# A change to a kernel

A Trainium2 kernel in raw Bass. Each change is traced through the code before it is run; then its result is given, and at the end why.

## The inputs

From the reference program:

~~~python
D_MODEL = 1024
BATCH = 1
SEQ = 256
DEPTH = 2
HEAD_DIM = 64
MIX_WIDTH = D_MODEL
MOBA_HEADS = 6
MLSTM_HEADS = 4
SWA_Q_HEADS = 6
SWA_KV_HEADS = 2
MOBA_WIDTH = MOBA_HEADS * HEAD_DIM
MLSTM_WIDTH = MLSTM_HEADS * HEAD_DIM
SWA_Q_WIDTH = SWA_Q_HEADS * HEAD_DIM
SWA_KV_WIDTH = SWA_KV_HEADS * HEAD_DIM
MOBA_BLOCK = 256
MOBA_TOPK = 3
MOBA_Q_CHUNK = 64
MLSTM_CHUNK = 64
CONV_WIDTH = 4
SWA_WINDOW = 128
ROPE_THETA = 10000.0
D_FF = 4 * D_MODEL
NORM_EPS = 1e-6
IN_SPLITS = (MOBA_WIDTH, MOBA_WIDTH, MOBA_WIDTH, SWA_Q_WIDTH, SWA_KV_WIDTH, SWA_KV_WIDTH, 2 * MLSTM_WIDTH, MLSTM_WIDTH, MLSTM_WIDTH, MLSTM_HEADS, MLSTM_HEADS)
IN_WIDTH = sum(IN_SPLITS)
GRID_W = 64
NA_HEADS = 8
NA_HEAD_DIM = 64
NA_WIN_ROWS = 8
NA_WIN_COLS = 16
NA_QCOL_BLOCK = NA_WIN_COLS
NA_KCOL_BLOCK = 2 * NA_WIN_COLS
SW_HEADS = 8
SW_KV_HEADS = 2
SW_HEAD_DIM = 64
SW_WINDOW = 128
SW_BLOCK = 128
REL_BUCKETS = 32
REL_MAX_DIST = 128
D_FF_2 = 2816
N_BRANCHES = 2
EPS = 1e-6
NEG = -1e30
def setup_inputs(seed=0):
    out = dict(first_inputs(seed))
    for name, value in second_inputs(seed + 1).items():
        if name != "x":
            out[name + "_2"] = value
    return out
def setup_inputs(seed=0):
    import zlib
    import numpy as np
    out = dict(_drawn_inputs(seed))
    spreads = {}
    factors = {'conv_b': 4.1,
     'igate_b': 8.0,
     'mlstm_norm': 4.509,
     'moba_q_norm': 8.0,
     'moba_k_norm': 8.0,
     'swa_q_norm': 8.0,
     'swa_k_norm': 8.0,
     'swa_sinks': 3.648,
     'ffn1_norm_2': 4.041,
     'mix_norm_2': 4.414,
     'b_gate_2': 8.0,
     'na_q_norm_2': 8.0,
     'na_k_norm_2': 8.0,
     'na_rpb_2': 8.0,
     'sw_q_norm_2': 8.0,
     'sw_k_norm_2': 8.0,
     'sw_sink_2': 8.0,
     't5_rel_table_2': 8.0,
     'ffn2_norm_2': 4.126}
    for name, (base, spread) in spreads.items():
        noise = np.random.default_rng([zlib.crc32(name.encode()), seed]).standard_normal(out[name].shape)
        drawn = base * np.exp(spread * noise) if base else spread * noise
        out[name] = __import__('jax').numpy.asarray(drawn.astype(out[name].dtype))
    for name, factor in factors.items():
        out[name] = (out[name] * factor).astype(out[name].dtype)
    return out
~~~

## The kernel

This version passes the check below. Parts that the changes do not touch are left out, as marked.

~~~python
from contextlib import ExitStack
import numpy as np
import concourse.bass as bass
from concourse import mybir
from concourse.alu_op_type import AluOpType as ALU
F32 = mybir.dt.float32
F32R = mybir.dt.float32r
ACT = mybir.ActivationFunctionType
X = mybir.AxisListType.X
P = 128
S = 256
T = S // P
D = 1024
DC = D // P
DEPTH = 2
HD = 64
# ... lines 17 to 21 left out
MOBA, LSTM, SWA, SWA_KV = 6, 4, 6, 2
# ... lines 23 to 29 left out
ZXI, ZXF, ZLQ, ZQK, ZSQ, ZXV, ZXO, ZMV, ZSV = (sum(WIDTH1[m] for m in ORDER1[:ORDER1.index(n)])
                                               for n in ("xi", "xf", "lq", "mq", "sq", "xv", "xo", "mv", "sv"))
QK1 = 2 * MOBA + SWA + SWA_KV
GRID_W = 64
GRID_H = S // GRID_W
NA, SW, SW_KV = 8, 8, 2
# ... lines 36 to 38 left out
BUCKETS, MAX_DIST = 32, 128
# ... lines 40 to 54 left out
RAW, RING = 3, 4
PROBS = 4
GROUP = 512
C_LN1, C_LN2, C_CONV, C_CONVB, C_IB, C_FB, C1 = 0, 8, 16, 32, 36, 37, 38
C2_FFN1, C2_MIX, C2_FFN2, C2_BG, C2_GAIN, C2 = 0, 8, 16, 24, 40, 44
R_GAIN, R_MN, R_SINK, R1 = 0, 256, 512, 518
# ... lines 61 to 69 left out
OUT_HALF = DC // 2
# ... lines 71 to 114 left out
        self.unit = 0
# ... lines 116 to 121 left out
        before = self.release.get(bank)
        self.release[bank] = released_by
        return n, before
    def mark(self, name, n=1):
        self.marks[name] = self.marks.get(name, 0) + n
        return self.marks[name]
    def at(self, name):
        return self.marks.get(name, 0)
def build(nc, a, out):
    ctx = ExitStack()
    with ctx:
        at = [-(-nc.sbuf_base // 64) * 64]
        def sb(name, shape, dt=F32, offset=None):
# ... lines 135 to 157 left out
        t5_tab = sb("t5_tab", [BUCKETS + 1, SW])
# ... lines 159 to 163 left out
        prow1 = sb("prow1", [P, DEPTH, R1])
        prow2 = sb("prow2", [P, DEPTH, SW])
# ... lines 166 to 169 left out
        rstd_h = sb("rstd_h", [P, 64])
# ... lines 171 to 174 left out
        esum = sb("esum", [P, PROBS, T])
        esink = sb("esink", [P, PROBS, T])
        tot = sb("tot", [P, PROBS, T])
        rinv = sb("rinv", [P, PROBS, T])
# ... lines 179 to 185 left out
        def over(name, shape, dt=F32):
# ... lines 187 to 189 left out
        z1 = over("z1", [P, T, IN1])
        qk = over("qk", [P, T, QK1 * HD])
# ... lines 192 to 199 left out
        t5_rel = sb("t5_rel", [SW, REL], offset=o[0])
        lstm_h = over("lstm_h", [P, T, LSTM * HD])
        assert o[0] <= hidden1
        qk_b = [sb("qk_b0", [P, T, 2 * MOBA * HD], offset=hk1_at),
# ... lines 204 to 206 left out
        lstm_q = sb("lstm_q", [P, T, LSTM * HD], offset=xT_at)
# ... lines 208 to 223 left out
        ones = over("ones", [LSTM, S])
        g_row = over("g_row", [LSTM, 2, S])
        g_u = over("g_u", [LSTM, S])
        assert o[0] <= t5_bias0 + 4 * T * SW * S
# ... lines 228 to 242 left out
        probT1 = sb("prob_t1", [P, PROBS, GROUP], offset=scr0 + 4096)
        mixed = [sb(f"mixed{i}", [P, 2, S], offset=scr0 + 2048 * i) for i in range(2)]
        summed = [sb(f"summed{i}", [P, S], offset=scr0 + 4096 + 1024 * i) for i in range(2)]
        prob = [work[:, i * GROUP:(i + 1) * GROUP] for i in range(PROBS)]
        acc = [ctx.enter_context(nc.psum_tensor(f"acc{i}", [P, GROUP], F32)) for i in range(4)]
        sc = [ctx.enter_context(nc.psum_tensor(f"sc{i}", [P, GROUP], F32)) for i in range(2)]
        tp = [ctx.enter_context(nc.psum_tensor(f"tp{i}", [P, GROUP], F32)) for i in range(2)]
        t5_dram = nc.dram_tensor("t5_by_distance", [SW, REL], F32).ap()
        t5_skew = nc.dram_tensor("t5_skew", [P, T, SW, S], F32).ap()
        na_skew = nc.dram_tensor("na_skew", [DEPTH, P, T, NA, S], F32).ap()
        slab_in = [sem(f"slab_in{i}") for i in range(RAW)]
        names = """x_in base_in const_in na_skewed0 na_skewed1 t5_row t5_out t5_turned t5_in bias_in stored
            unit_hi unit_lo units_used act_chain dve_chain
            tp_full0 tp_full1 acc_full0 acc_full1 acc_full2 acc_full3 sc_full0 sc_full1
            x_new a_hi a_lo sq_ready sq_added ms_ready rstd_ready diag_ready rbc_ready
            part_ready sum_ready pre_ready hid_hi hid_lo gate_ready silu_ready gated_ready
            z_act z_dve zg_ready gain_ready
# ... lines 260 to 266 stand in the diff
        acc_full = [s[f"acc_full{i}"] for i in range(4)]
        na_skewed = [s["na_skewed0"], s["na_skewed1"]]
        sc_full = [s["sc_full0"], s["sc_full1"]]
        act_chain, dve_chain = s["act_chain"], s["dve_chain"]
        LAYER1 = dict(z_act=2 * len(G1), qsq_ready=2, qms_ready=3, qrs_ready=3, tables_ready=1, rope_a_ready=2,
                      rope_b_ready=2, rope_sum=2, qk_ready=2, conv_seen=2, gates_seen=1, gate_abs=1, gate_ln=1,
# ... lines 273 to 279 stand in the diff
                      summed_ready=DC, merged_hi=DC, merged_lo=DC, bias_in=16)
        def wait(eng, what):
            if what is not None:
                eng.wait_ge(what[0], what[1])
        def value(b, name, n):
            return s[name], b.at(name) + n
        def tick(eng, b, chain, ins):
            ins.then_inc(chain, 1)
            eng.wait_ge(chain, b.mark("chain"))
# ... lines 289 to 291 left out
        def act_split(act, b, to):
            while b.made < min(to, len(PLAN)):
                u = b.made
                n, j = width_of(u), u // 2
                if u % 2 == 0:
                    act.wait_ge(slab_in[j % RAW], (j // RAW + 1) * 16)
                if u >= RING:
                    act.wait_ge(s["units_used"], u - RING + 1)
                nc.scalar.activation(w_hi[u % RING][:, 0:n], raw[j % RAW][:, (u % 2) * HALF:(u % 2) * HALF + n],
                                     ACT.Copy).then_inc(s["unit_hi"], 1)
                b.made += 1
        def dve_split(dve, b, to):
            while b.made < min(to, len(PLAN)):
                u = b.made
                n, j = width_of(u), u // 2
                dve.wait_ge(s["unit_hi"], u + 1)
                nc.vector.tensor_tensor(w_lo[u % RING][:, 0:n], raw[j % RAW][:, (u % 2) * HALF:(u % 2) * HALF + n],
                                        w_hi[u % RING][:, 0:n].bitcast(F32), ALU.subtract).then_inc(s["unit_lo"], 1)
                b.made += 1
# ... lines 311 to 340 left out
        def act_chunk(act, b, to, gain, n):
            if b.at("x_new"):
                act.wait_ge(s["x_new"], b.at("x_new"))
# ... lines 344 to 360 left out
        def dve_square(dve, b, n):
# ... lines 362 to 367 left out
            nc.vector.tensor_tensor(sumsq[:, :], sumsq[:, :], sq[n % 2][:, :], ALU.add).then_inc(s["sq_added"], 1)
# ... lines 369 to 391 left out
        def dve_ms(dve, b):
            bank, n, _ = rsum_fill(b)
            dve.wait_ge(tp_full[bank], n)
            nc.vector.tensor_scalar(ms2[:, :], tp[bank][:, 0:2 * T].rearrange("p (t i) -> p t i", i=2)[:, :, 0], 1.0 / D,
                                    EPS, ALU.mult, ALU.add).then_inc(s["ms_ready"], 1)
# ... lines 397 to 402 left out
        def dve_diag(dve, b):
            dve.wait_ge(s["rstd_ready"], b.at("rsum"))
            for t in range(T):
                ins = nc.vector.tensor_scalar(diag[:, t, :], ident[:, :], rstd[:, t:t + 1], None, ALU.mult)
            ins.then_inc(s["diag_ready"], 1)
# ... lines 408 to 454 left out
        def dve_sum(dve, b, to, bank=None):
            bank = (b.mark("tile") - 1) % 4 if bank is None else bank
            n = b.mark("part")
            dve.wait_ge(s["part_ready"], n)
            nc.vector.tensor_tensor(to, acc[bank][:, S:2 * S], part[n % 2][:, :], ALU.add).then_inc(s["sum_ready"], 1)
        def dve_x(dve, b, scale, n):
            bank = (b.mark("tile") - 1) % 4
            dve.wait_ge(s["units_used"], b.unit)
            tick(dve, b, dve_chain, nc.vector.scalar_tensor_tensor(
                out=x[:, n, :], in0=acc[bank][:, 0:S], scalar=scale, in1=x[:, n, :], op0=ALU.mult, op1=ALU.add))
            nc.vector.scalar_tensor_tensor(out=x[:, n, :], in0=acc[bank][:, S:2 * S], scalar=scale, in1=x[:, n, :],
                                           op0=ALU.mult, op1=ALU.add).then_inc(s["x_new"], 1)
            b.mark("x_new")
        def dve_x_half(dve, b, n, units):
            bank = (b.mark("tile") - 1) % 4
            dve.wait_ge(s["units_used"], units)
            nc.vector.tensor_tensor(x[:, n, :], acc[bank][:, 0:S], x[:, n, :], ALU.add).then_inc(s["x_new"], 1)
            b.mark("x_new")
        def pe_tile_half(pe, b, src, released_by, need=None):
# ... lines 474 to 476 left out
            for c in range(DC):
                if need is not None:
# ... lines 479 to 481 left out
        def act_down(act, b, n_units, to, gain):
            for n in range(DC):
                b.unit += n_units
                b.mark("tile")
                b.mark("x_new")
                act_split(act, b, b.unit + RING - 1)
                if to is not None:
                    act_chunk(act, b, to, gain, n)
                    act_square(act, b, n)
        def dve_down(dve, b, n_units, scale, to, gain):
            for n in range(DC):
                b.unit += n_units
                dve_split(dve, b, b.unit + RING - 1)
                dve_x(dve, b, scale, n)
                if to is not None:
                    dve_next(dve, b, to, gain, n)
        X1, X2 = OUT_HALF // 2 + OUT_HALF + DC, 3 * DC
        X_DONE = DEPTH * (X1 + X2)
        blk = ctx.enter_context(nc.Block())
        BASE = (("pcol1", pcol1), ("ident", ident), ("neg_half", half), ("ones_m", ones_m))
        CONSTS = ((pcol2, "pcol2"), (onehot, "onehot"), (rope_c, "rope_c"), (rope_s, "rope_s"), (mask_m, "mask_m"),
                  (mask_s, "mask_s"), (pick, "pick"), (mask_n, "mask_n"), (ones, "ones"))
        n_const = len(CONSTS) + 4
        SKEWS = [(l, r) for l in range(DEPTH) for r in range(GRID_H)]
        SKEW_AT = {SLABS * (i + 1) // 24: lr for i, lr in enumerate(SKEWS)}
        @blk.sync
        def _(sp):
            sp.dma_start(x[:, :, :], a["x"]).then_inc(s["x_in"], 16)
            for name, dst in BASE:
# ... lines 511 to 522 stand in the diff
                    t, i = r // 2, r % 2
                    for kr in range(GRID_H):
                        row = (NA_ROWS - 1 - r + kr) * RPB_W + NA_COLS - 1
                        src = bass.AP(a["rpb"].tensor, l * (NA * RPB_H * RPB_W) + row,
                                      [[RPB_H * RPB_W, NA], [-1, GRID_W], [1, GRID_W]])
                        dst = na_skew[l, i * GRID_W:(i + 1) * GRID_W, t, :, kr * GRID_W:(kr + 1) * GRID_W]
# ... lines 529 to 534 stand in the diff
            sp.wait_ge(s["stored"], 16 * DC)
        RSUM1, BCAST1 = 1, 3
        G_K, G_MOBA, G_SWA, G_X, G_V = range(1, len(G1))
        TYPES1 = (((0, MOBA, 0), (MOBA, MOBA, 1)), ((0, SWA, 2), (SWA, SWA_KV, 3)))
        QK_HEADS = ((0, 2 * MOBA), (2 * MOBA, QK1))
        R1_AT = (0, T * 2 * MOBA, T * QK1)
        HALVES1 = (slice(0, P), slice(P, 3 * P))
        HEADS1 = []
        for i in range(LSTM):
            HEADS1.append(dict(lstm=True, q=i // 2, k=2 + i // 2, v=ZXV + i * HD, h=i))
        for i in range(MOBA):
            HEADS1.append(dict(lstm=False, q=i // 2, k=MOBA // 2 + i // 2, v=ZMV + i * HD, sink=None, chunk=i // 2,
                               mask=mask_m, n=i))
        for i, j in enumerate(SWA_ORDER):
            HEADS1.append(dict(lstm=False, q=MOBA + i // 2, k=MOBA + SWA // 2, v=ZSV + (i % 2) * HD, sink=j,
                               chunk=5 + i // 2, mask=mask_s, n=MOBA + i))
        N1 = len(HEADS1)
        SWA_TURN, Y_TURN = LSTM + 2, LSTM + MOBA
        HEADS2 = []
        for i in range(NA):
            HEADS2.append(dict(q=i // 2, k=i // 2, half=i % 2, v=ZVA + i * HD, sink=None, chunk=i // 2, bias=na_bias,
                               h=i))
        for i, j in enumerate(SW_ORDER):
            HEADS2.append(dict(q=4 + i // 2, k=4, half=i % 2, v=ZVS + (i % 2) * HD, sink=j, chunk=4 + i // 2,
# ... lines 559 to 561 left out
        def fills1(b, l):
# ... lines 563 to 571 left out
            for i in range(0, N1, 2):
# ... lines 573 to 580 left out
                if i == Y_TURN:
                    f["y"] = next_tp(b, value(b, "y_lo", 1))
            for i, hd in enumerate(HEADS1):
# ... lines 584 to 586 left out
        def outs1(b):
            f = {}
            _, before = b.fill(("acc", 0), value(b, "lstm_seen", 1))
# ... lines 590 to 612 left out
        def pe_pairs(pe, b, heads, after_scores, beside):
# ... lines 614 to 626 left out
            def turn(i):
                bank, k, before = fills[i]["tp"]
                wait(pe, value(b, "prob_ready", i + 1))
# ... lines 630 to 660 left out
        def dve_heads(dve, b, heads, beside):
# ... lines 662 to 665 left out
            def first(i):
# ... lines 667 to 672 left out
                for t in range(T):
                    start = HIGHEST if hd["sink"] is None else nsink[:, hd["sink"]:hd["sink"] + 1]
                    ins = nc.vector.tensor_tensor_reduce(prob[p][:, tiles[t]], sc[bank][:, tiles[t]],
                                                         hd["bias"][:, t, hd["h"], :], 1.0, start, ALU.add, ALU.min,
                                                         nmx[:, p, t:t + 1])
                ins.then_inc(s["score_seen"], 1)
            def second(i):
                hd, p = heads[i], i % PROBS
                wait(dve, value(b, "exp_done", i + 1))
                soft_scale(dve, b, hd, p, tiles).then_inc(s["prob_ready"], 1)
# ... lines 683 to 700 left out
        def soft_scale(dve, b, hd, p, tiles):
            total = esum
            if hd["sink"] is not None:
                tick(dve, b, dve_chain, nc.vector.tensor_tensor(tot[:, p, :], esum[:, p, :], esink[:, p, :], ALU.add))
                total = tot
            tick(dve, b, dve_chain, nc.vector.reciprocal(rinv[:, p, :], total[:, p, :]))
            for t in range(T):
                ins = nc.vector.tensor_scalar(prob[p][:, tiles[t]], prob[p][:, tiles[t]], rinv[:, p, t:t + 1], None,
                                              ALU.mult)
            return ins
        def soft_exp(hd, p, sinks, tiles):
            if hd["sink"] is not None:
                nc.scalar.activation(esink[:, p, :], nmx[:, p, :], ACT.Exp, bias=sinks[:, hd["sink"]:hd["sink"] + 1])
            for t in range(T):
                ins = nc.scalar.activation(prob[p][:, tiles[t]], prob[p][:, tiles[t]], ACT.Exp, scale=-1.0,
                                           bias=nmx[:, p, t:t + 1], accum_out=esum[:, p, t:t + 1])
            return ins
        def act_heads(act, b, heads, sinks, beside):
# ... lines 719 to 721 left out
            def exps(i):
                wait(act, value(b, "score_seen", i + 1))
                soft_exp(heads[i], i % PROBS, sinks, tiles).then_inc(s["exp_done"], 1)
# ... lines 725 to 745 left out
        def by_head(t):
            return t.rearrange("p t (h d) -> p t h d", d=HD)
# ... lines 748 to 762 left out
        def pe_layer1(pe, b, l):
# ... lines 764 to 814 left out
            def turn(i):
# ... lines 816 to 820 left out
                else:
                    wait(pe, value(b, "prob_ready", hd["n"] + 1))
# ... lines 823 to 857 left out
            for g, (c0, w) in enumerate(G1[:G_V]):
# ... lines 859 to 880 left out
                if g == G_K and l == 0:
                    pe.wait_ge(s["const_in"], 16 * n_const)
# ... lines 883 to 897 left out
            def out_chunk(c):
# ... lines 899 to 902 left out
                if c in (3, 4):
                    wait(pe, value(b, "y_lo", 1))
                else:
                    pe.wait_ge(s["pair_lo"], pair0 + (c + 1 if c < 3 else c - 1))
                for n in range(OUT_HALF):
                    mm = half_block(u, c % 2 * OUT_HALF + n, act_b, c, acc[2 + n // 2][:, n % 2 * S:(n % 2 + 1) * S],
                                    c == 0 and n % 2 == 0, c == DC - 1)
                    if c == DC - 1 and n == 1:
                        mm.then_inc(s["tile_done"], 1)
# ... lines 912 to 914 left out
            for i in range(0, N1, 2):
                turn(i)
                turn(i + 1)
                if i == 0:
                    scores(2)
                    wait(pe, value(b, "qk_ready", 1))
# ... lines 921 to 924 left out
                if i == SWA_TURN:
                    wait(pe, value(b, "qk_ready", 2))
# ... lines 927 to 936 left out
                if i == Y_TURN:
                    wait(pe, value(b, "y_ready", 1))
# ... lines 939 to 966 left out
                bank, before = tile_bank(b, (s["x_new"], b.mark("x_new")))
# ... lines 968 to 975 left out
        def act_layer1(act, b, l, next_gain):
# ... lines 977 to 983 left out
            def squares(k):
                h0, h1 = QK_HEADS[k]
# ... lines 986 to 995 left out
            def decay_exps(m):
                wait(act, value(b, "d_seen", m + 1))
                for t in range(T):
                    ins = nc.scalar.activation(w1[:, m, HALVES1[t]], w1[:, m, HALVES1[t]], ACT.Exp,
                                               bias=gcol[:, t, 0, m:m + 1], scale=-1.0)
                ins.then_inc(s["w_ready"], 1)
            for g, (c0, w) in enumerate(G1[:G_V]):
# ... lines 1003 to 1011 left out
                if g == G_SWA:
# ... lines 1013 to 1018 left out
                    for m in range(LSTM):
                        decay_exps(m)
                        if m == 1:
                            act_split(act, b, b.unit - n + RING + 1)
                if g == G_X:
                    squares(1)
                act_split(act, b, b.unit + RING - 1)
# ... lines 1026 to 1031 left out
            zxo = z1[:, :, ZXO:ZXO + LSTM * HD]
            wait(act, value(b, "z_act", 2 * G_V))
            nc.scalar.activation(zxo, zxo, ACT.Sigmoid).then_inc(s["xo_ready"], 1)
            def copy(i):
                bank, k, _ = f["turn", i]
                act.wait_ge(tp_full[bank], k)
                nc.scalar.copy(probT1[:, i % PROBS, 0:3 * P], tp[bank][:, 0:3 * P]).then_inc(s["probT_ready"], 1)
# ... lines 1039 to 1043 left out
            def exps(i):
                hd = HEADS1[i]
                wait(act, value(b, "score_seen", hd["n"] + 1))
                soft_exp(hd, i % PROBS, prow1[:, l, R_SINK:R_SINK + SWA], HALVES1).then_inc(s["exp_done"], 1)
            def pair(i):
                bank, k, _, _ = out_banks[i]
                act.wait_ge(acc_full[bank], k)
                nc.scalar.activation(act_b[:, HEADS1[i]["chunk"], 0, :], acc[bank][:, 0:S], ACT.Copy)\
# ... lines 1052 to 1054 left out
            for i in range(0, N1, 2):
# ... lines 1056 to 1065 left out
                if i < Y_TURN:
                    act_split(act, b, u0 + RING + i // 2)
                if i == Y_TURN + 2:
                    act_split(act, b, u0 + RING + Y_TURN // 2)
                if i + PROBS < N1:
                    exps(i + PROBS)
                    exps(i + PROBS + 1)
                if i == LSTM:
                    evict(G_V)
                if i == Y_TURN:
                    bank, k, _ = f["y"]
                    act.wait_ge(tp_full[bank], k)
                    nc.scalar.activation(act_b[:, 3:5, 0, :], tp[bank][:, :].rearrange("p (c s) -> p c s", s=S), ACT.Copy)\
                        .then_inc(s["y_hi"], 1)
            act_split(act, b, u0 + RING + Y_TURN // 2 + 1)
            pair(N1 - 2)
# ... lines 1082 to 1099 stand in the diff
                act.wait_ge(s["pre_ready"], k)
                nc.scalar.activation(h[:, 2 * p:2 * p + 2, 0, :], pre[p % 2][:, :, :], ACT.Square)
                if p >= 2:
                    act.wait_ge(s["hid_lo"], k - 2)
                nc.scalar.activation(sqh[p % 2][:, :, :], pre[p % 2][:, :, :], ACT.Square)\
                    .then_inc(s["hid_hi"], 1)
            for n in range(FC1):
                b.unit += 1
                act_split(act, b, b.unit + RING - 1)
# ... lines 1109 to 1119 left out
        def dve_layer1(dve, b, l, next_gain):
            f = {}
            def gates_in():
                bank, k, _ = f["gates"]
                dve.wait_ge(tp_full[bank], k)
                nc.vector.tensor_scalar(g_in[:, :], tp[bank][0:LSTM, 0:S], pcol1[0:LSTM, l, C_IB:C_IB + 1], None,
                                        ALU.add)
                nc.vector.tensor_scalar(g_f[:, :], tp[bank][0:LSTM, S:2 * S], pcol1[0:LSTM, l, C_FB:C_FB + 1], None,
                                        ALU.add).then_inc(s["gates_seen"], 1)
                wait(dve, value(b, "gates_seen", 1))
                nc.vector.scalar_tensor_tensor(out=g_e[:, :], in0=g_f[:, :], scalar=-1.0, in1=g_f[:, :], op0=ALU.mult,
                                               op1=ALU.min).then_inc(s["gate_abs"], 1)
            def gates_sum():
                wait(dve, value(b, "gate_ln", 1))
                tick(dve, b, dve_chain, nc.vector.scalar_tensor_tensor(
                    out=g_f[:, :], in0=g_f[:, :], scalar=0.0, in1=g_e[:, :], op0=ALU.min, op1=ALU.subtract))
                tick(dve, b, dve_chain, nc.vector.tensor_tensor_scan(g_cum[:, :], ones[:, :], g_f[:, :], 0.0,
                                                                     ALU.mult, ALU.add))
                tick(dve, b, dve_chain, nc.vector.tensor_tensor(g_u[:, :], g_in[:, :], g_cum[:, :], ALU.subtract))
                tick(dve, b, dve_chain, nc.vector.tensor_tensor_scan(g_m[:, :], g_u[:, :], g_u[:, :], 0.0,
                                                                     ALU.max, ALU.max))
                nc.vector.tensor_scalar(g_row[:, 0, :], g_m[:, :], -1.0, None, ALU.mult)
                nc.vector.scalar_tensor_tensor(out=g_row[:, 1, :], in0=g_cum[:, :], scalar=-1.0, in1=g_m[:, :],
                                               op0=ALU.mult, op1=ALU.subtract).then_inc(s["gate_rows"], 1)
# ... lines 1144 to 1148 left out
            def decay(m):
                bank, k, _ = f["d", m]
                dve.wait_ge(tp_full[bank], k)
                nc.vector.tensor_tensor(w1[:, m, :], tp[bank][:, 0:3 * P], mask_m[:, :], ALU.add)\
                    .then_inc(s["d_seen"], 1)
            def taps(i):
                wait(dve, value(b, "conv_seen", i + 1))
                for k in range(TAPS):
                    for c in (2 * i, 2 * i + 1):
                        wcol = pcol1[:, l, C_CONV + c * TAPS + TAPS - 1 - k:C_CONV + c * TAPS + TAPS - k]
                        if k == 0:
                            ins = nc.vector.tensor_scalar(cv1[:, c, :], xT[:, c, :], wcol,
                                                          pcol1[:, l, C_CONVB + c:C_CONVB + c + 1], ALU.mult, ALU.add)
                        else:
                            if c % 2 == 0:
                                wait(dve, value(b, "conv_done", i * TAPS + k))
                            ins = nc.vector.scalar_tensor_tensor(out=cv1[:, c, k:S], in0=xT[:, c, 0:S - k], scalar=wcol,
                                                                 in1=cv1[:, c, k:S], op0=ALU.mult, op1=ALU.add)
                    ins.then_inc(s["conv_done"], 1)
            def mean_squares(k):
                wait(dve, value(b, "qsq_ready", k + 1))
                m0, m1 = R1_AT[k], R1_AT[k + 1]
                tick(dve, b, dve_chain, nc.vector.tensor_reduce(ssq[:, m0:m1].rearrange("p (t h) -> p t h", t=T),
                                                                by_head(sq1[k][:, :, :]), X, ALU.add))
                nc.vector.tensor_scalar(msq[:, m0:m1], ssq[:, m0:m1], 1.0 / HD, EPS, ALU.mult, ALU.add)\
                    .then_inc(s["qms_ready"], 1)
            def rope_a(k):
                wait(dve, value(b, "z_act", 2 * (G_SWA + k)))
                wait(dve, value(b, "tables_ready", 1))
                h0, h1 = QK_HEADS[k]
                for hh, nh, y in TYPES1[k]:
                    zz = by_head(z1[:, :, ZQK + h0 * HD:ZQK + h1 * HD])[:, :, hh:hh + nh, :]
                    for t in range(T):
                        ins = nc.vector.tensor_tensor(by_head(qk[:, :, :])[:, t, h0 + hh:h0 + hh + nh, :], zz[:, t],
                                                      rope_gc[:, t, y:y + 1, :].broadcast_to([P, nh, HD]), ALU.mult)
                ins.then_inc(s["rope_a_ready"], 1)
            def rope_sum(k):
                h0, h1 = QK_HEADS[k]
                to = qk[:, :, h0 * HD:h1 * HD]
                wait(dve, value(b, "rope_a_ready", k + 1))
                wait(dve, value(b, "rope_b_ready", k + 1))
                nc.vector.tensor_tensor(to, to, qk_b[k][:, :, :], ALU.add).then_inc(s["rope_sum"], 1)
            def normalise(k):
                h0, h1 = QK_HEADS[k]
                m0, m1 = R1_AT[k], R1_AT[k + 1]
                to = by_head(qk[:, :, h0 * HD:h1 * HD])
                wait(dve, value(b, "rope_sum", k + 1))
                wait(dve, value(b, "qrs_ready", k + 1))
                r = rstd_h[:, m0:m1].rearrange("p (t h) -> p t h", t=T)
                nc.vector.tensor_tensor(to, to, r.unsqueeze(3).broadcast_to([P, T, h1 - h0, HD]), ALU.mult)\
                    .then_inc(s["qk_ready"], 1)
            def lstm_probs(m):
# ... lines 1201 to 1203 left out
                for t in range(T):
                    ins = nc.vector.scalar_tensor_tensor(out=w1[:, m, HALVES1[t]], in0=sc[bank][:, HALVES1[t]],
                                                         scalar=HD ** -0.5, in1=w1[:, m, HALVES1[t]], op0=ALU.mult,
                                                         op1=ALU.mult, accum_out=den[:, t, m:m + 1])
                ins.then_inc(s["lstm_prob"], 1)
            def first(i):
                hd, p = HEADS1[i], i % PROBS
                bank, k, _ = f["sc", i]
                if i >= LSTM + PROBS:
                    tb, tk, _ = f["turn", i - PROBS]
                    dve.wait_ge(tp_full[tb], tk)
                dve.wait_ge(sc_full[bank], k)
                for t in range(T):
                    start = HIGHEST if hd["sink"] is None else nsink[:, hd["sink"]:hd["sink"] + 1]
                    ins = nc.vector.tensor_tensor_reduce(prob[p][:, HALVES1[t]], sc[bank][:, HALVES1[t]],
# ... lines 1219 to 1228 stand in the diff
                c = HEADS1[i]["chunk"]
                nc.vector.tensor_tensor(act_b[:, c, 1, :], acc[bank][:, 0:S], act_b[:, c, 0, :].bitcast(F32),
                                        ALU.subtract).then_inc(s["pair_lo"], 1)
            m0, m1 = R1_AT[2], R1_AT[2] + T * LSTM
            hh = lstm_h[:, :, :].rearrange("p t (h d) -> p (t h) d", d=HD)
            def y_first():
                wait(dve, value(b, "floor_ready", 1))
                wait(dve, value(b, "lstm_prob", LSTM))
                tick(dve, b, dve_chain, nc.vector.scalar_tensor_tensor(out=dabs[:, :, :], in0=den[:, :, :], scalar=-1.0,
                                                                       in1=den[:, :, :], op0=ALU.mult, op1=ALU.max))
                tick(dve, b, dve_chain, nc.vector.tensor_tensor(dabs[:, :, :], dabs[:, :, :], floor[:, :, :], ALU.max))
                tick(dve, b, dve_chain, nc.vector.reciprocal(drec[:, :, :], dabs[:, :, :]))
                bank, k, _ = out_banks["lstm"]
                dve.wait_ge(acc_full[bank], k)
# ... lines 1243 to 1264 stand in the diff
                if g == 0:
                    dve_split(dve, b, b.unit - n + 2 + RING - 1)
                    dve_ms(dve, b)
                    f = fills1(b, l)
                if g == G_K:
                    dve_split(dve, b, b.unit - n + RING)
# ... lines 1271 to 1276 stand in the diff
                    nc.vector.tensor_copy(t5_rel[:, :], sc[0][0:SW, :]).then_inc(s["t5_row"], 1)
                if g == G_MOBA:
                    dve_split(dve, b, b.unit - n + RING)
                    taps(1)
                    dve_split(dve, b, b.unit - n + RING + 2)
                    gate_columns()
                    decay(0)
                if g == G_SWA:
                    if l == 0:
                        dve.wait_ge(s["const_in"], 16 * n_const)
                        for i in range(DEPTH):
                            for y in range(4):
                                ins = nc.vector.tensor_scalar(gain2[:, i, y:y + 1],
                                                              pcol2[:, i, C2_GAIN + y:C2_GAIN + y + 1],
                                                              -HD ** -0.5 if y % 2 == 0 else 1.0, None, ALU.mult)
                        ins.then_inc(s["gain_ready"], 1)
                    nc.vector.tensor_scalar(nsink[:, 0:SWA], prow1[:, l, R_SINK:R_SINK + SWA], -1.0, None, ALU.mult)\
# ... lines 1294 to 1296 left out
                    dve_split(dve, b, b.unit - n + RING)
                    decay(3)
                    mean_squares(0)
                    dve_split(dve, b, b.unit - n + RING + 1)
                    rope_a(0)
                if g == G_X:
                    dve_split(dve, b, b.unit - n + RING)
                    rope_sum(0)
                    dve_split(dve, b, b.unit - n + RING + 1)
                    normalise(0)
                    dve_split(dve, b, b.unit - n + RING + 2)
# ... lines 1308 to 1310 left out
                dve_split(dve, b, b.unit + RING - 1)
            out_banks = outs1(b)
            u0 = b.unit
            for i in range(0, N1, 2):
                if i == 0:
                    lstm_probs(2)
                    lstm_probs(3)
                    mean_squares(1)
                if i + PROBS < N1:
# ... lines 1320 to 1340 stand in the diff
                    nc.vector.tensor_tensor(act_b[:, 3:5, 1, :], tp[bank][:, :].rearrange("p (c s) -> p c s", s=S),
                                            act_b[:, 3:5, 0, :].bitcast(F32), ALU.subtract).then_inc(s["y_lo"], 1)
            dve_split(dve, b, u0 + RING + Y_TURN // 2 + 1)
            pair(N1 - 2)
            gain = pcol1[:, l, C_LN2:C_LN2 + DC]
            b.unit = u0 + DC // 2 + OUT_HALF
            dve_split(dve, b, b.unit + RING - 1)
            def next_chunk(n):
                dve_next(dve, b, act_a, gain, n)
            for m in range(OUT_HALF // 2):
                if m == 0:
                    wait(dve, value(b, "tile_done", 1))
                else:
                    dve.wait_ge(s["units_used"], b.unit)
                xs = x[:, 2 * m:2 * m + 2, :].rearrange("p c s -> p (c s)")
                nc.vector.tensor_tensor(xs, acc[2 + m][:, :], xs, ALU.add).then_inc(s["x_new"], 1)
                b.mark("x_new")
                next_chunk(2 * m)
                next_chunk(2 * m + 1)
# ... lines 1360 to 1366 stand in the diff
                next_chunk(n)
            layer_over(b, LAYER1)
            def pre_of(p):
                wait(dve, (s["rbc_ready"], b.at("bcast")))
                dve.wait_ge(s["sum_ready"], part0 + 2 * p + 2)
                nc.vector.scalar_tensor_tensor(out=pre[p % 2][:, :, :], in0=pre[p % 2][:, :, :], scalar=0.0, in1=r_of(2),
                                               op0=ALU.max, op1=ALU.mult).then_inc(s["pre_ready"], 1)
# ... lines 1374 to 1379 left out
            for n in range(FC1):
                b.unit += 1
                dve_split(dve, b, b.unit + RING - 1)
# ... lines 1383 to 1400 left out
        def pool_layer1(pool, b, l):
            pool_norm(pool, b)
            if l == 0:
                pool.wait_ge(s["const_in"], 16 * n_const)
            gain = prow1[:, l, 0:4 * HD].rearrange("p (y d) -> p y d", d=HD)
            for t in range(T):
                nc.gpsimd.tensor_tensor(rope_gc[:, t], rope_c[:, t], gain, ALU.mult)
                for i in range(2):
                    to, frm = slice(i * 32, i * 32 + 32), slice(32 - i * 32, 64 - i * 32)
                    ins = nc.gpsimd.tensor_tensor(rope_gs[:, t, :, to], rope_s[:, t, :, to], gain[:, :, frm], ALU.mult)
            ins.then_inc(s["tables_ready"], 1)
            if l == 0:
# ... lines 1413 to 1415 left out
                for t in range(T):
                    src = bass.AP(t5_dram.tensor, S - 1 - t * P, [[REL, SW], [-1, P], [1, S]])
                    pool.dma_start(t5_skew[:, t, :, :].rearrange("p h k -> h p k"), src).then_inc(s["t5_turned"], 16)
            wait(pool, value(b, "tables_ready", 1))
            def root(k, m0, m1):
                wait(pool, value(b, "qms_ready", k))
                nc.gpsimd.tensor_tensor(rstd_h[:, m0:m1], msq[:, m0:m1], half[:, m0:m1], ALU.pow)\
                    .then_inc(s["qrs_ready"], 1)
            for k in range(2):
# ... lines 1425 to 1427 left out
                h0, h1 = QK_HEADS[k]
                for hh, n, y in TYPES1[k]:
                    zz = by_head(z1[:, :, ZQK + h0 * HD:ZQK + h1 * HD])[:, :, hh:hh + n, :]
                    for t in range(T):
                        for i in range(2):
                            to, frm = slice(i * 32, i * 32 + 32), slice(32 - i * 32, 64 - i * 32)
                            ins = nc.gpsimd.tensor_tensor(by_head(qk_b[k][:, :, :])[:, t, hh:hh + n, to],
                                                          zz[:, t, :, frm],
# ... lines 1436 to 1443 stand in the diff
        TILES2 = [c + i * P for c in (ZQA, ZQS, ZKA) for i in range(4)] + [ZKS]
        GAINS2 = [0, 0, 2, 2, 1, 1, 3]
        FILLS2 = (0, 1, 4, 5, 2, 3, 6)
        ZG_UNITS = 2 * DC
        GATE_STEPS = (0, 1, 2, 3, 4, 6, 7, 8, 9, 11, 12, 13, 14, 15)
        def pe_ffn2(pe, b, src):
# ... lines 1450 to 1458 left out
            for n in range(DC):
                bank, before = tile_bank(b, (s["x_new"], b.mark("x_new")))
# ... lines 1461 to 1468 left out
        def act_ffn2(act, b, to, gain):
# ... lines 1470 to 1478 left out
            for n in range(2 * FC2):
                b.unit += 1
                act_split(act, b, b.unit + RING - 1)
# ... lines 1482 to 1492 left out
        def dve_ffn2(dve, b, to, gain):
            part0 = b.at("part")
            def gate_of(p):
                dve.wait_ge(s["rbc_ready"], b.at("bcast"))
                dve.wait_ge(s["sum_ready"], part0 + 4 * p + 3)
                nc.vector.tensor_tensor(gated[p % 2][:, :, :], gated[p % 2][:, :, :], r_of(2), ALU.mult)\
                    .then_inc(s["gate_ready"], 1)
            def up_of(p):
                dve.wait_ge(s["sum_ready"], part0 + 4 * p + 4)
                tick(dve, b, dve_chain, nc.vector.tensor_tensor(upped[p % 2][:, :, :], upped[p % 2][:, :, :], r_of(2),
# ... lines 1503 to 1536 left out
        def pe_layer2(pe, b):
# ... lines 1538 to 1573 left out
            for m in range(DC // 2):
                for i in range(2):
                    u = pe_unit_in(pe, b)
                    pe.wait_ge(s["pair_lo"], b.at("pair") - (SC if i == 0 else 0))
                    for j in range(DC):
# ... lines 1579 to 1584 left out
                        if i == 1 and j == 3:
                            mm.then_inc(s["tile_done"], 1)
# ... lines 1587 to 1590 left out
                pe_tile_half(pe, b, act_a, (s["x_new"], b.mark("x_new")), merged if n == 0 else None)
# ... lines 1592 to 1594 left out
        def act_layer2(act, b, l, next_gain):
# ... lines 1596 to 1642 left out
            for n in range(DC):
                wait(act, value(b, "zg_ready", n + 1))
                for i in range(2):
                    ins = nc.scalar.activation(g2[:, n, i, :], g2[:, n, i, :], ACT.Sigmoid,
                                               bias=pcol2[:, l, C2_BG + i * DC + n:C2_BG + i * DC + n + 1])
                ins.then_inc(s["g_ready"], 1)
# ... lines 1649 to 1672 left out
        def dve_layer2(dve, b, l, next_gain):
# ... lines 1674 to 1680 left out
            def normalise(k, c, m0, m1):
                wait(dve, value(b, "qrs_ready", k))
                nh = (m1 - m0) // T
                zz = by_head(z2[:, :, c:c + nh * HD])
                r = rstd_h[:, m0:m1].rearrange("p (t h) -> p t h", t=T)
                nc.vector.tensor_tensor(zz, zz, r.unsqueeze(3).broadcast_to([P, T, nh, HD]), ALU.mult)\
                    .then_inc(s["normed"], 1)
            for g, (c0, w) in enumerate(G2):
# ... lines 1689 to 1713 left out
                nc.vector.tensor_scalar(z2[:, 1, c0:c0 + w], acc[group_banks(g)[1]][:, 0:w], rstd[:, 1:2], None,
                                        ALU.mult).then_inc(s["z_dve"], 1)
            part0 = b.at("part")
            def beside(i):
# ... lines 1718 to 1725 left out
                if n % 2:
# ... lines 1727 to 1729 left out
                    nc.vector.tensor_tensor(gg, gg, r_of(2), ALU.mult).then_inc(s["zg_ready"], 1)
# ... lines 1731 to 1734 left out
            for n in range(DC):
                if n % 2 == 0:
                    b.unit += 2
                    dve_split(dve, b, b.unit + RING - 1)
                    wait(dve, value(b, "tile_done", n // 2 + 1))
# ... lines 1740 to 1742 left out
                nc.vector.tensor_tensor(mixed[n % 2][:, :, :], acc[n % 4][:, :].rearrange("p (i s) -> p i s", s=S),
                                        g2[:, n, :, :], ALU.mult).then_inc(s["mixed_ready"], 1)
# ... lines 1745 to 1768 left out
        def pool_layer2(pool, b, l):
            if l == 0:
                pool.wait_ge(s["x_new"], DEPTH * X1 - DC)
# ... lines 1772 to 1779 left out
            for k, m0, m1 in ((1, 0, QKN), (2, QKN, QKN + QKS)):
                wait(pool, value(b, "qms_ready", k))
                nc.gpsimd.tensor_tensor(rstd_h[:, m0:m1], msq[:, m0:m1], half[:, m0:m1], ALU.pow)\
                    .then_inc(s["qrs_ready"], 1)
                if k == 1:
                    wait(pool, value(b, "qrs_ready", 1))
# ... lines 1786 to 1801 left out
        def _(act):
# ... lines 1803 to 1814 left out
            act.wait_ge(s["const_in"], 16 * n_const)
# ... lines 1816 to 1922 left out
~~~

## The check

Each version is built for the chip and then run in the instruction-level simulator with its race detector on. The run must end, and the outputs must be finite and agree with the reference within bounds. A version can fail by a data race, a semaphore race, a deadlock, NaN or inf, wrong values, a read of memory that it has not written, or a refusal by the build. The simulator fills memory that was never written with NaN and refuses most reads of bytes that still belong to an earlier tile. The race detector takes semaphore waits and drains, with what follows from them, as order. Queue order serves between TensorE's matmuls and transposes, except in the row-tile case below; on another engine it does not order a compute instruction's write after an earlier compute instruction's read, whatever the distance. It also counts as data races, when nothing orders them, two engines on one PSUM bank and 32-partition quadrant, reads included; two matmuls from different row tiles of one tiling mode into one bank and quadrant; and two Pool instructions in which different Q7 cores both read or both write the same 16 partitions, the cores being counted from each operand's start partition. A wait on an engine's compute instruction covers its earlier compute instructions. Most reads of SBUF or PSUM bytes last written under another tensor's name are refused, padding included.

## Change 1, to the kernel above

~~~diff
--- before.py
+++ after.py
@@ -260,7 +260,7 @@
             qsq_ready qms_ready qrs_ready tables_ready rope_a_ready rope_b_ready rope_sum qk_ready normed
             conv_seen gates_seen gate_abs gate_ln gate_rows gcol_ready floor_ready conv_done silu_conv xo_ready
             heads_t sink_ready score_seen d_seen w_ready lstm_prob exp_done prob_ready probT_ready pair_hi pair_lo
-            y_hi y_lo
+            y_hi y_lo y_gated y_sq y_unit
             lstm_seen y_ready bias_ready g_ready tile_done mixed_ready summed_ready merged_hi merged_lo""".split()
         s = {n: sem(n) for n in names}
         tp_full = [s["tp_full0"], s["tp_full1"]]
@@ -273,7 +273,7 @@
                       gate_rows=1, gcol_ready=1, floor_ready=1, conv_done=2 * TAPS, silu_conv=1, xo_ready=1, heads_t=5,
                       sink_ready=1, score_seen=MOBA + SWA, d_seen=LSTM, w_ready=LSTM, lstm_prob=LSTM,
                       exp_done=MOBA + SWA, prob_ready=MOBA + SWA, probT_ready=LSTM + MOBA + SWA, lstm_seen=1,
-                      y_ready=1, y_hi=1, y_lo=1, tile_done=1)
+                      y_ready=1, y_hi=1, y_lo=1, y_gated=1, y_sq=1, y_unit=1, tile_done=1)
         LAYER2 = dict(z_act=len(G2), z_dve=len(G2), zg_ready=DC, qsq_ready=2, qms_ready=2, qrs_ready=2, normed=2,
                       heads_t=7, sink_ready=1, score_seen=NA + SW, exp_done=NA + SW, prob_ready=NA + SW,
                       probT_ready=NA + SW, bias_ready=1, g_ready=DC, tile_done=DC // 2, mixed_ready=DC,
@@ -511,12 +511,6 @@
                 sp.dma_start(dst[:], a[name]).then_inc(s["base_in"], 16)
             for j in range(RAW):
                 sp.dma_start(raw[j][:, :], a["slabs"][j]).then_inc(slab_in[j], 16)
-            sp.dma_start(t5_tab[0:BUCKETS, :], a["t5_rel_table_2"]).then_inc(s["const_in"], 16)
-            sp.dma_start(t5_tab[BUCKETS:BUCKETS + 1, :], a["ones"][0:1, 0:SW]).then_inc(s["const_in"], 16)
-            for dst, name in CONSTS:
-                sp.dma_start(dst[:], a[name]).then_inc(s["const_in"], 16)
-            for dst, name in ((prow1, "prow1"), (prow2, "prow2")):
-                sp.dma_start(dst[:], a[name].broadcast_to([P, DEPTH, dst.shape[2]])).then_inc(s["const_in"], 16)
             for j in range(RAW, SLABS):
                 if j in SKEW_AT:
                     l, r = SKEW_AT[j]
@@ -529,6 +523,13 @@
                         sp.dma_start(dst.rearrange("p h k -> h p k"), src).then_inc(na_skewed[l], 16)
                 sp.wait_ge(s["unit_lo"], 2 * (j - RAW) + 2)
                 sp.dma_start(raw[j % RAW][:, :], a["slabs"][j]).then_inc(slab_in[j % RAW], 16)
+                if j == RAW + 1:
+                    sp.dma_start(t5_tab[0:BUCKETS, :], a["t5_rel_table_2"]).then_inc(s["const_in"], 16)
+                    sp.dma_start(t5_tab[BUCKETS:BUCKETS + 1, :], a["ones"][0:1, 0:SW]).then_inc(s["const_in"], 16)
+                    for dst, name in CONSTS:
+                        sp.dma_start(dst[:], a[name]).then_inc(s["const_in"], 16)
+                    for dst, name in ((prow1, "prow1"), (prow2, "prow2")):
+                        sp.dma_start(dst[:], a[name].broadcast_to([P, DEPTH, dst.shape[2]])).then_inc(s["const_in"], 16)
             for n in range(DC):
                 sp.wait_ge(s["x_new"], X_DONE - DC + n + 1)
                 sp.dma_start(out[:, n, :], x[:, n, :]).then_inc(s["stored"], 16)
@@ -1082,18 +1083,14 @@
             gain = pcol1[:, l, C_LN2:C_LN2 + DC]
             b.unit = u0 + DC // 2 + OUT_HALF
             act_split(act, b, b.unit + RING - 1)
-            def new(n):
+            for n in range(DC):
+                if n >= OUT_HALF or n % 2 == 0:
+                    b.mark("x_new")
                 act_chunk(act, b, act_a, gain, n)
+                if n >= OUT_HALF:
+                    b.unit += 1
+                    act_split(act, b, b.unit + RING - 1)
                 act_square(act, b, n)
-            for n in range(0, OUT_HALF, 2):
-                b.mark("x_new")
-                new(n)
-                new(n + 1)
-            for n in range(OUT_HALF, DC):
-                b.unit += 1
-                act_split(act, b, b.unit + RING - 1)
-                b.mark("x_new")
-                new(n)
             layer_over(b, LAYER1)
             def squares_of(p):
                 k = b.mark("hid")
@@ -1219,10 +1216,20 @@
                                                          hd["mask"][:, HALVES1[t]], 1.0, start, ALU.add, ALU.min,
                                                          nmx[:, p, t:t + 1])
                 ins.then_inc(s["score_seen"], 1)
-            def second(i):
-                hd = HEADS1[i]
-                wait(dve, value(b, "exp_done", hd["n"] + 1))
-                soft_scale(dve, b, hd, i % PROBS, HALVES1).then_inc(s["prob_ready"], 1)
+            def seconds(i):
+                hd, p = HEADS1[i], i % PROBS
+                wait(dve, value(b, "exp_done", hd["n"] + 2))
+                total = esum
+                if hd["sink"] is not None:
+                    tick(dve, b, dve_chain, nc.vector.tensor_tensor(tot[:, p:p + 2, :], esum[:, p:p + 2, :],
+                                                                    esink[:, p:p + 2, :], ALU.add))
+                    total = tot
+                tick(dve, b, dve_chain, nc.vector.reciprocal(rinv[:, p:p + 2, :], total[:, p:p + 2, :]))
+                for j in (p, p + 1):
+                    for t in range(T):
+                        ins = nc.vector.tensor_scalar(prob[j][:, HALVES1[t]], prob[j][:, HALVES1[t]],
+                                                      rinv[:, j, t:t + 1], None, ALU.mult)
+                    ins.then_inc(s["prob_ready"], 1)
             def pair(i):
                 bank, _, _, k = out_banks[i]
                 dve.wait_ge(s["pair_hi"], k)
@@ -1243,22 +1250,12 @@
                 nc.vector.tensor_tensor(hh, acc[bank][:, :].rearrange("p (m d) -> p m d", d=HD),
                                         drec[:, :, :].rearrange("p t h -> p (t h)").unsqueeze(2)
                                         .broadcast_to([P, T * LSTM, HD]), ALU.mult).then_inc(s["lstm_seen"], 1)
-                wait(dve, value(b, "lstm_seen", 1))
-                wait(dve, value(b, "xo_ready", 1))
-                tick(dve, b, dve_chain, nc.vector.tensor_tensor(lstm_h[:, :, :], lstm_h[:, :, :],
-                                                                z1[:, :, ZXO:ZXO + LSTM * HD], ALU.mult))
-                tick(dve, b, dve_chain, nc.vector.tensor_tensor(lstm_q[:, :, :], lstm_h[:, :, :], lstm_h[:, :, :],
-                                                                ALU.mult))
+            def y_mean():
+                wait(dve, value(b, "y_sq", 1))
                 tick(dve, b, dve_chain, nc.vector.tensor_reduce(ssq[:, m0:m1].rearrange("p (t h) -> p t h", t=T),
                                                                 by_head(lstm_q[:, :, :]), X, ALU.add))
                 nc.vector.tensor_scalar(msq[:, m0:m1], ssq[:, m0:m1], 1.0 / HD, EPS, ALU.mult, ALU.add)\
                     .then_inc(s["qms_ready"], 1)
-            def y_second():
-                wait(dve, value(b, "qrs_ready", 3))
-                tick(dve, b, dve_chain, nc.vector.tensor_tensor(hh, hh, rstd_h[:, m0:m1].unsqueeze(2)
-                                                                .broadcast_to([P, T * LSTM, HD]), ALU.mult))
-                g = prow1[:, l, R_MN:R_MN + LSTM * HD].unsqueeze(1).broadcast_to([P, T, LSTM * HD])
-                nc.vector.tensor_tensor(lstm_h[:, :, :], lstm_h[:, :, :], g, ALU.mult).then_inc(s["y_ready"], 1)
             for g, (c0, w) in enumerate(G1[:G_V]):
                 n = len(wide_units("", c0, w))
                 b.unit += n
@@ -1271,6 +1268,8 @@
                     gates_in()
                     taps(0)
                     dve_split(dve, b, b.unit - n + RING + 1)
+                    if l == 0:
+                        dve.wait_ge(s["const_in"], 16 * n_const)
                     gates_sum()
                 if g == G_MOBA and l == 0:
                     dve.wait_ge(sc_full[0], f["t5"][0])
@@ -1320,21 +1319,17 @@
                     first(i + PROBS)
                     first(i + PROBS + 1)
                 if LSTM <= i + 2 < N1:
-                    second(i + 2)
-                    second(i + 3)
+                    seconds(i + 2)
                 if i - 2 >= LSTM:
                     pair(i - 2)
                 if i <= Y_TURN:
                     dve_split(dve, b, u0 + RING - 1 + i // 2)
                 if i == 0:
                     rope_a(1)
-                if i == 2:
-                    rope_sum(1)
-                    normalise(1)
                 if i == LSTM:
                     y_first()
                 if i == LSTM + 2:
-                    y_second()
+                    y_mean()
                 if i == Y_TURN:
                     bank = f["y"][0]
                     wait(dve, value(b, "y_hi", 1))
@@ -1360,7 +1355,7 @@
             for n in range(OUT_HALF, DC):
                 b.unit += 1
                 src = (acc[1], acc[0], sc[0], sc[1])[n - OUT_HALF]
-                dve_split(dve, b, b.unit + RING - 1)
+                dve_split(dve, b, b.unit + RING - 2)
                 dve.wait_ge(s["units_used"], b.unit)
                 nc.vector.tensor_tensor(x[:, n, :], src[:, 0:S], x[:, n, :], ALU.add).then_inc(s["x_new"], 1)
                 b.mark("x_new")
@@ -1436,8 +1431,31 @@
                                                           rope_gs[:, t, y:y + 1, to].broadcast_to([P, n, 32]), ALU.mult)
                 ins.then_inc(s["rope_b_ready"], 1)
                 root(k + 1, R1_AT[k], R1_AT[k + 1])
-            root(3, R1_AT[2], R1_AT[2] + T * LSTM)
+            h0, h1 = QK_HEADS[1]
+            to = qk[:, :, h0 * HD:h1 * HD]
+            wait(pool, value(b, "rope_a_ready", 2))
+            wait(pool, value(b, "rope_b_ready", 2))
+            nc.gpsimd.tensor_tensor(to, to, qk_b[1][:, :, :], ALU.add).then_inc(s["rope_sum"], 1)
+            wait(pool, value(b, "rope_sum", 2))
+            wait(pool, value(b, "qrs_ready", 2))
+            r = rstd_h[:, R1_AT[1]:R1_AT[2]].rearrange("p (t h) -> p t h", t=T)
+            nc.gpsimd.tensor_tensor(by_head(to), by_head(to), r.unsqueeze(3).broadcast_to([P, T, h1 - h0, HD]), ALU.mult)\
+                .then_inc(s["qk_ready"], 1)
+            wait(pool, value(b, "lstm_seen", 1))
+            wait(pool, value(b, "xo_ready", 1))
+            nc.gpsimd.tensor_tensor(lstm_h[:, :, :], lstm_h[:, :, :], z1[:, :, ZXO:ZXO + LSTM * HD], ALU.mult)\
+                .then_inc(s["y_gated"], 1)
+            wait(pool, value(b, "y_gated", 1))
+            nc.gpsimd.tensor_tensor(lstm_q[:, :, :], lstm_h[:, :, :], lstm_h[:, :, :], ALU.mult).then_inc(s["y_sq"], 1)
+            m0, m1 = R1_AT[2], R1_AT[2] + T * LSTM
+            root(3, m0, m1)
             wait(pool, value(b, "qrs_ready", 3))
+            hh = lstm_h[:, :, :].rearrange("p t (h d) -> p (t h) d", d=HD)
+            nc.gpsimd.tensor_tensor(hh, hh, rstd_h[:, m0:m1].unsqueeze(2).broadcast_to([P, T * LSTM, HD]), ALU.mult)\
+                .then_inc(s["y_unit"], 1)
+            wait(pool, value(b, "y_unit", 1))
+            g = prow1[:, l, R_MN:R_MN + LSTM * HD].unsqueeze(1).broadcast_to([P, T, LSTM * HD])
+            nc.gpsimd.tensor_tensor(lstm_h[:, :, :], lstm_h[:, :, :], g, ALU.mult).then_inc(s["y_ready"], 1)
             pool_norm(pool, b)
             layer_over(b, LAYER1)
         QKN, QKS = T * 2 * NA, T * (SW + SW_KV)
~~~

### Trace

1. The diff, hunk by hunk.
   - `names`: adds semaphores `y_gated y_sq y_unit`.
   - `LAYER1`: adds 1 for each of them.
   - SP start: removes the `const_in` DMAs (t5_tab, CONSTS, prow1, prow2).
   - SP slab loop: issues the same DMAs at `j == RAW + 1`, after slab 4.
   - ACT output projection: one loop over n. For n >= 4 the split follows `act_chunk` and precedes `act_square`.
   - DVE: `second` becomes `seconds`, on slots p and p+1 of esum, esink, tot and rinv.
   - DVE: `y_first` loses gating and squaring. `y_mean` keeps the reduction. `y_second` goes.
   - DVE G_K: adds a `const_in` wait before `gates_sum` for l == 0.
   - DVE head loop: calls `seconds(i + 2)`, drops `rope_sum(1)` and `normalise(1)`, calls `y_mean` at i == 6.
   - DVE tail: split target becomes `b.unit + RING - 2`.
   - Pool: gains rope sum 1, normalise 1, gating, square, rstd scaling and gain, on qk, qk_b[1], lstm_h, lstm_q and rstd_h.

2. Constants: can SP reach the DMAs? RAW = 3, so j = 4 issues them after `sp.wait_ge(s["unit_lo"], 2 * (j - RAW) + 2)`, that is unit_lo >= 4. Units 0..5 sit in slabs 0..2, loaded unconditionally. `act_split` needs `units_used` only from u = 4, so units 0..3 need nothing from PE. In group 0 DVE splits to `b.unit - n + 2 + RING - 1` = 5, passing 4. The first printed const waits on PE (`g == G_K`) and on DVE come after group 0. Pool's wait blocks no earlier split. No cycle.

3. Who reads constants early? `ones` is read by the scan in `gates_sum`, now behind DVE's own `const_in` wait. `mask_m` in `decay(0)` comes at G_MOBA, later on DVE. `nsink` reads prow1 at G_SWA, behind the wait. Pool waits before prow1 and rope_c. ACT reads R_SINK in `exps`, after `score_seen` from DVE, which had waited for the constants. `gates_in` reads pcol1, which is in BASE and not moved. PE's reads of pick, onehot and t5_tab ahead of its printed wait would lie in omitted lines. The wait value `16 * n_const` is the total for len(CONSTS) + 4 DMAs, and all are still issued, so partial completions cannot meet it. The Trainium skill's DMA page says only the full count shows that data landed, and these waits ask for the full count.

4. ACT/DVE tail: does RING - 2 match the later ACT split? Let U be b.unit after `u0 + DC // 2 + OUT_HALF`. Both engines have made U+3.
   - n = 4. DVE: b.unit = U+1, target U+3, nothing to make. It waits units_used U+1, and PE has unit index U. It increments x_new. ACT finishes chunk 4, sets b.unit = U+1, and splits to U+4; u = U+3 needs units_used >= U, already met.
   - n = 5. DVE target is U+4, needing unit_hi U+4. ACT gives that after chunk 4, whose x_new is already incremented. PE uses index U+1, already made.
   - n = 7. DVE target is U+6; ACT split to U+6 after chunk 6. PE needs index U+3, made at DVE's n = 5.
   With the old target U+4 at n = 4, DVE would have waited on a split placed behind its own x_new; the reduced target avoids that.

5. Could an ACT split stall on a slab? At n = 7 the last u is U+6. If even, its slab waits for unit_lo >= U+2, and DVE has U+6 by then. `act_square` follows a split whose conditions are all met. After the loop ACT has U+7 and DVE U+6. The FC1 loop opens with `dve_split(dve, b, b.unit + RING - 1)` = U+8, which catches up, and the first FFN units U+4 and U+5 are already made. The x_new marks fall at n = 0, 2, 4, 5, 6, 7, six as before. This closes.

6. `seconds(i)`: called for i+2 = 4, 6, ..., 14, so p is 0 or 2 and p+2 <= 4 = PROBS. Heads 4..9 are MOBA and 10..15 SWA, so a pair never mixes sinks. For i = 4, `exp_done` >= n+2 = 2 covers heads 4 and 5. For 14, n = 10 gives 12 = MOBA + SWA. ACT makes heads i+4 and i+5 together, from scores DVE released one trip before `seconds`, so no circular wait. `prob_ready` gets two increments per call, one after each head's last scale, matching PE's `hd["n"] + 1`.

7. Is rinv rewritten while the old scale may still read it? Slot p for head 8 was last read by `seconds(4)` in trip 2. Head 8's reciprocal follows exp_done, hence ACT's wait on score_seen for head 8, made by `first(8)` in trip 4, later on DVE. That wait covers the older reads. esum and esink rewriting by ACT stands behind the same score_seen. tot to reciprocal to scale goes through `tick`.

8. Pool rope sum: it waits for `rope_a_ready` 2 and `rope_b_ready` 2, then `rope_sum` 2, then `qrs_ready` 2. The last needs DVE's `mean_squares(1)`, at i == 0 and still present. Does the mixed semaphore race? DVE makes rope_sum 1 and qk_ready 1 in G_X, before `rope_a(1)`. Pool increments only after `rope_a_ready` 2, which covers both DVE increments and DVE's own wait on rope_sum 1. So value 1 is always DVE's and 2 always Pool's. For l = 1, DVE's increments follow PE work that waited qk_ready 2.

9. Is qk ready in time? PE waits `qk_ready` 2 at i == 6. Pool needs nothing from DVE past trip 0 for it, while PE's earlier turns need only earlier probabilities. qk_b[1] is now read by Pool; its address is in omitted lines. PE's wait at trip 6 orders anything behind PE from there.

10. The y path: `y_first` at i == 4 increments lstm_seen. Pool waits it and `xo_ready`, multiplies lstm_h, waits `y_gated`, writes lstm_q, increments `y_sq`. The lstm_q bytes at xT_at were read by DVE taps, which lstm_seen covers. DVE `y_mean` at i == 6 waits y_sq, reduces, increments qms_ready 3; Pool's `root(3)` waits that, and both later products have waits (`qrs_ready` 3, `y_unit` 1). PE waits `y_ready` at i == 10. Pool needs only DVE's trip 6, so the chain moves forward.

11. Pool legality: every new operand is in SBUF, starts at partition 0 and spans 128, so the cores keep their own partitions. Patterns have at most three free dims: `by_head(to)` is t, h, d, with a step-0 broadcast. fp32 elementwise products and adds are ordinary Pool work. The GPSIMD page of the Trainium skill warns that consecutive Pool instructions are no barrier between cores; each dependent pair here has a semaphore wait.

12. Later overwrites: the next users of lstm_h, z1 and rstd_h come behind PE's y_ready wait, which covers all earlier Pool reads. The three new counts are in LAYER1, so `value` gives 2 in the second layer, matching one increment per layer.

13. Weighing: no printed line gives a fault. The riskiest new access is Pool's read of qk_b[1] with the in-place update of qk, closed for its consumers by `wait(pe, value(b, "qk_ready", 2))`; next is the deferred constant load, closed on DVE by the new wait before `gates_sum`. The residual risk lies in omitted overlays and in PE constant reads. The forecast is a pass.

Verdict before the run: it passes the check (chance of passing: 82 in 100).

### Result

The version passed the check.

## Why change 1 passed

A near version failed with a data race:

~~~text
RaceCondition: Single-core race (core 0)
READ(ones_122) without proper synchronization with prior op WRITE(ones_122) that updates const_in to 176, but this READ only waited on const_in >= 0. The prior op is SDMA packets on HWDGE queue of SP (qSPDynamicHW) engines 0,1,2,3 (#20 on engine 0).
Prior Instruction I-168 :  SP DMACopy out=[dt.float32@ones_122_set:[[256, 4], [1, 256]]] in=[dt.float32@in_ones_set:[[256, 4], [1, 256]]] queue=qSPDynamicHW mode=Copy oob_is_err=True cce_op=AluOpType.bypass single_packet=False ant_dge_precooked=True  update:S[const_in]+=16
[cut]
~~~

From that version to this one:

~~~diff
--- before.py
+++ after.py
@@ -1269,4 +1269,6 @@
                     taps(0)
                     dve_split(dve, b, b.unit - n + RING + 1)
+                    if l == 0:
+                        dve.wait_ge(s["const_in"], 16 * n_const)
                     gates_sum()
                 if g == G_MOBA and l == 0:
~~~

The easiest break was the constant load. The change removes those DMAs from the head of the SP queue and issues them at `if j == RAW + 1:`, behind `sp.wait_ge(s["unit_lo"], ...)` with value 4, so they land much later. The first DVE reader is the scan in `gates_sum`, which takes `ones[:, :]` in group G_K. The only DVE wait on `const_in` printed before this change is in G_SWA, later than that scan. The new `dve.wait_ge(s["const_in"], 16 * n_const)` ahead of `gates_sum()` keeps it right. `n_const` is 9 + 4 = 13, so it waits for 208, the total of all the constant DMAs.

The near version lacks exactly those two lines. Its message names a read of `ones` against the SP DMA that writes it, which "updates const_in to 176", with the read having "only waited on const_in >= 0". The count agrees: two `t5_tab` DMAs and nine CONSTS, `ones` last, give 11 × 16 = 176. The message prints no reading instruction; the scan is likely.

The message shows the deciding fault, a read of DMA data with no wait on its semaphore. The DMA page of the Trainium skill gives the value to wait for: only the full semaphore count shows that the data landed. The late SP issue causes no cycle, since DVE has split five units by its first `dve_split` in group 0.

On a chip. No chip run of this version is shown, and a pass in the simulator leaves that open.

The trace in hindsight. The forecast was right. Step 3 decided it: it named `ones` as read by the scan in `gates_sum`, "now behind DVE's own `const_in` wait", and took the full total as the value, which is 208. Step 2 correctly closed the question of SP reaching the DMAs (`unit_lo` 4 against five units split). The recount of step 4 holds, and so do the head and slot counts of steps 6 and 7. Steps 3, 9 and 12 leaned on omitted lines: early constant reads on PE, the overlay on `qk_b[1]`, and the later users of `lstm_h`, `z1` and `rstd_h`. The pass settles those doubts for the checker.

To carry over. When constant DMAs are moved later in a queue, find each engine's first read of each constant and check that a full-count wait on the load's semaphore, or another wait that covers the load, stands before it on that engine or on one it has waited for; a wait placed for a later reader does not serve.
